# A change to a kernel

A Trainium2 kernel in raw Bass. Each change is traced through the code before it is run; then its result is given, and at the end why.

## The inputs

From the reference program:

~~~python
D_MODEL = 1024
BATCH = 1
SEQ = 256
DEPTH = 2
CTX_LEN = 256
GRID_W = 64
GLA_HEADS = 4
GLA_KEY = D_MODEL // 2
GLA_VAL = D_MODEL
GLA_DK = GLA_KEY // GLA_HEADS
GLA_DV = GLA_VAL // GLA_HEADS
GLA_GATE_RANK = 16
GLA_TAU = 16.0
GLA_CHUNK = 64
MLA_HEADS = D_MODEL // 128
MLA_Q_RANK = 3 * D_MODEL // 8
MLA_KV_RANK = D_MODEL // 4
MLA_NOPE = 128
MLA_ROPE = 64
MLA_V = 128
MLA_SCALE = (MLA_NOPE + MLA_ROPE) ** -0.5
ROPE_F = MLA_ROPE // 4
ROPE_BASE = 10000.0
Q_BLOCK = 128
CONV_CH = D_MODEL
CONV_WIDTH = 31
D_FF = 128 * ((8 * D_MODEL // 3 + 127) // 128)
FFN_CONV_WIDTH = 3
DN_ALPHA = (2.0 * DEPTH) ** 0.25
DN_BETA = (8.0 * DEPTH) ** -0.25
NORM_EPS = 1e-6
IN_SPLITS = (GLA_KEY, GLA_KEY, GLA_VAL, GLA_VAL, GLA_GATE_RANK, GLA_GATE_RANK,
             MLA_Q_RANK, MLA_KV_RANK, MLA_ROPE, 2 * CONV_CH, 3 * D_MODEL)
N_IN = sum(IN_SPLITS)
N_MIXERS = 4
HEAD_DIM = 64
N_HEADS = D_MODEL // HEAD_DIM
ROT_DIM = HEAD_DIM // 4
ROPE_THETA = 500000.0
N_HEADS_DIL = 8
def setup_inputs(seed=0):
    out = dict(first_inputs(seed))
    for name, value in second_inputs(seed + 1).items():
        if name != "x":
            out[name + "_2"] = value
    return out
def setup_inputs(seed=0):
    import zlib
    import numpy as np
    out = dict(_drawn_inputs(seed))
    spreads = {}
    factors = {'ctx': 7.696,
     'c_ctx': 4.781,
     'b_ada': 5.178,
     'b_in': 8.0,
     'gla_wa_f': 8.0,
     'gla_ba_f': 8.0,
     'gla_wa_b': 8.0,
     'gla_ba_b': 8.0,
     'gla_norm_g': 8.0,
     'mla_q_norm': 8.0,
     'mla_kv_norm': 8.0,
     'mla_wuq': 8.0,
     'mla_wukv': 3.214,
     'mla_wo': 2.933,
     'conv_db': 8.0,
     'conv_ln_g': 8.0,
     'conv_ln_b': 8.0,
     'ffn_db': 8.0,
     'g_ple_2': 7.563}
    for name, (base, spread) in spreads.items():
        noise = np.random.default_rng([zlib.crc32(name.encode()), seed]).standard_normal(out[name].shape)
        drawn = base * np.exp(spread * noise) if base else spread * noise
        out[name] = __import__('jax').numpy.asarray(drawn.astype(out[name].dtype))
    for name, factor in factors.items():
        out[name] = (out[name] * factor).astype(out[name].dtype)
    return out
~~~

## The kernel

This version passes the check below. Parts that the changes do not touch are left out, as marked.

~~~python
import math
from contextlib import ExitStack
import numpy as np
import concourse.bass as bass
from concourse import mybir
F32 = mybir.dt.float32
F32R = mybir.dt.float32r
U8 = mybir.dt.uint8
I32 = mybir.dt.int32
ALU = mybir.AluOpType
ACT = mybir.ActivationFunctionType
AX = mybir.AxisListType.X
P = 128
D = 1024
KD = D // P
# ... lines 16 to 18 left out
RING = 3
# ... lines 20 to 38 left out
def shape_constants():
    i = np.arange(P)
    cols, at = ([], []), {}
    def add(name, m, late=0):
        at[name] = (late, sum(c.shape[1] for c in cols[late]), m.shape[1])
# ... lines 44 to 67 left out
    masks = []
    for s in LEVELS:
        same = (i[:, None] // (2 * s)) == (i[None, :] // (2 * s))
        late = (i // s) % 2 == 1
        masks += [same & ~late[:, None] & late[None, :], same & late[:, None] & ~late[None, :]]
# ... lines 73 to 83 left out
    return (np.concatenate(cols[0], 1), np.concatenate(cols[1], 1),
            np.concatenate(masks, 1).astype(np.float32), at)
def vector_rows(a):
# ... lines 87 to 89 left out
    for l in range(2):
# ... lines 91 to 96 left out
        out.append((f"bkr{l}", b[C_KR:C_KR + 64].rearrange("(r p) -> r p", p=64)))
        for name, key in (("ada", "b_ada"), ("baf", "gla_ba_f"), ("bab", "gla_ba_b"), ("gn", "gla_norm_g"),
# ... lines 99 to 107 left out
class Plan:
    def __init__(self):
# ... lines 110 to 112 left out
        self.strand, self.pool, self.turn = "gemm", None, {}
        self.on("gemm", *range(BANKS))
        self.first, self.count, self.chunk0 = {}, {}, {}
        self.units, self.unit_at, self.split_after = [], {}, {}
        self.narrow, self.narrow_done, self.narrow_first, self.narrow_after = [], [], {}, {}
    def on(self, strand, *pool):
        self.strand, self.pool = strand, pool
        self.turn.setdefault(pool, 0)
# ... lines 121 to 124 left out
    def place(self, t):
        self.signals[self.strand] += 1
        b = self.pool[self.turn[self.pool] % len(self.pool)]
        self.turn[self.pool] += 1
        self.used[b] += 1
        self.tile_at[t], self.tile_bank[t], self.tile_use[t] = (self.strand, self.signals[self.strand]), b, self.used[b]
    def tiles(self, name, n):
        self.reserve(name, n)
        for j in range(n):
            self.place(self.first[name] + j)
    def gemm(self, name, chunks, split=lambda i: False, after=lambda j: None, done=0, total=0):
        if not done:
            self.reserve(name, total or sum(ends for _, ends in chunks))
            self.chunk0[name] = len(self.chunk_at)
# ... lines 139 to 157 left out
    def narrow_gemm(self, name, chunks, tiles_of):
        self.narrow_first[name] = len(self.narrow)
        self.reserve(name, sum(sum(ends) for _, ends in chunks))
        self.chunk0[name], t = len(self.chunk_at), self.first[name]
# ... lines 162 to 182 left out
def build(nc, a, consts, late_consts, masks, const_at, out):
# ... lines 184 to 186 left out
    def new(name, shape, at, dt=F32):
        size = (int(np.prod(shape[1:])) * (1 if dt == U8 else 4) + 63) // 64 * 64
        assert at + size <= limit, (name, at + size - limit)
        return nc.alloc_sbuf_tensor_at(name, list(shape), dt, offset=at), at + size
# ... lines 191 to 197 left out
    groups, where, r0 = [], {}, 0
    for name, ap in rows:
        where[name] = r0
        n, did = ap.shape[0], 0
        while did < n:
            k = min(n - did, P - r0 % P)
            groups.append((name, did, k, r0))
            did, r0 = did + k, r0 + k
    NG = (r0 + P - 1) // P
    X, AH, AL, WH, WL, b_at = area(
        base, ("resid", [P, KD, 512]), ("operand_a_hi", [P, KD, 512], F32R), ("operand_a_lo", [P, KD, 512], F32R),
        ("weights_hi", [P, 2, KD, P], F32R), ("weights_lo", [P, 2, KD, P], F32R))
    AF, _ = area(base + KD * 2048, ("operand_a", [P, KD, 512]))
    B, g_at = area(b_at, ("operand_b", [P, KD, 512]))
    G, at = area(g_at, ("merged", [P, KD, 512]))
    RAW, CN, MK, VEC, MOD, CT, SC, RSC, GR, ST, TA, td_at = area(
        at, ("wring", [P, RING, CHUNK]), ("consts", [P, consts.shape[1]]), ("level_masks", [P, masks.shape[1]], U8),
        ("vectors", [P, NG * P]), ("mod", [P, 2, 48, 2]), ("c_cols", [P, 2, KD]), ("silu_c", [P, KD, 2]), ("row_scale", [P, 4]),
        ("gate_rank", [P, 512]), ("stats", [P, 2, 4]), ("tmp_act", [P, 4, 512]))
    TD, t_at = area(td_at, ("tmp_dve", [P, 4, 512]))
    UP, s_at = area(t_at, ("ffn_up", [P, 4, 2, SEQ + 2]))
    WA, BV, _ = area(t_at, ("gate_w", [P, 1024]), ("v_bias", [P, D]))
    SS, _ = area(t_at, ("gla_state", [P, 2, 4, DV]))
    PB, PT, _ = area(t_at, ("probs", [P, 2, 512]), ("probs_t", [P, 2, 512]))
    VS, _ = area(b_at, ("vector_rows", [P, NG, P]))
    AR, _ = area(td_at - 8192 - 64 - 2048, ("mod_rows", [P, 4, P]))
    XT, _ = area(g_at, ("token_rows", [P, 4, D]))
    V, _ = area(g_at, ("gla_v", [P, 4, D]))
    Q, K, CF, CB, AT, E, _ = area(
        s_at, ("gla_q", [P, 4, 512]), ("gla_k", [P, 4, 512]), ("gla_cf", [P, 4, 512]), ("gla_cb", [P, 4, 512]),
        ("gla_att", [P, 2, 4, SEQ]), ("gla_e", [P, 2, 4, SEQ]))
    KT, _ = area(s_at + 4 * 8192, ("gla_kt", [P, 2, 2, 512]))
    CV, SQC, _ = area(base + KD * 4096, ("conv_out", [P, KD, 512]), ("conv_sq", [P, KD, 512]))
    HP, _ = area(base + KD * 6144, ("conv_in", [P, HPS, 2, SEQ + 2 * HALF]))
    QRT, _ = area(base + KD * 6144, ("mla_qr", [P, 4, 512]))
    E2, _ = area(td_at, ("gla_e_more", [P, 2, 4, SEQ]))
    QN, KN, KR, VM, _ = area(s_at, ("mla_qn", [P, MH, 512]), ("mla_kn", [P, MH, 512]), ("mla_kr", [P, 512]),
                             ("mla_v", [P, 4, D]))
    QR = [QRT[:, i, :] for i in range(4)]
    CQ, _ = area(s_at, ("latents", [P, 5, 512]))
    CQS, _ = area(s_at + KD * 2048, ("latent_squares", [P, 5, 512]))
    SQB, _ = area(b_at, ("squares_b", [P, KD, 512]))
    SQG, _ = area(g_at, ("squares_g", [P, KD, 512]))
    H2, _ = area(s_at, ("ffn_h", [P, FT1, 512]))
    H2N, _ = area(s_at, ("ffn_h_split", [P, FT1, 512], F32R))
    QK, V2, C2, PTK, P2, CS, SN, _ = area(
        s_at, ("b2_qk", [P, 24, SEQ]), ("b2_v", [P, 2, 1536]), ("late_consts", [P, late_consts.shape[1]]),
        ("ple_t", [P, 2, SEQ]), ("ple_rows", [P, 2, SEQ]), ("b2_cos", [P, SEQ]), ("b2_sin", [P, SEQ]))
    HN, _ = area(s_at, ("ff_h", [P, 16, 512], F32R))
    Y, SQ2, _ = area(g_at, ("b2_y", [P, KD, SEQ]), ("b2_sq", [P, KD, SEQ]))
    PW, _ = area(b_at + KD * 1024, ("ple_add", [P, KD, SEQ]))
    B2, _ = area(b_at, ("b2_operand", [P, KD, SEQ]))
    ZS, _ = area(td_at - 8192, ("stick_z", [P, 2, 2, 384]))
    LF, _ = area(td_at, ("stick_failures", [P, 2, 2, 384]))
    XS, _ = area(t_at, ("stick_arg", [P, 2, 2, 384]))
    PD, _ = area(t_at, ("dil_probs", [P, 2, 768]))
    PDT, _ = area(g_at, ("dil_probs_t", [P, 2, 768]))
    NH, NL, _ = area(base + KD * 4096, ("narrow_hi", [P, 4, KD, P], F32R), ("narrow_lo", [P, 4, KD, P], F32R))
    AN, _ = area(base + KD * 2048, ("operand_narrow", [P, KD, 512], F32R))
# ... lines 257 to 261 left out
    def low_made(v):
        return (ev("narrow_lo_pool") if low_on_pool(v) else ev("narrow_lo"),
                sum(low_on_pool(i) == low_on_pool(v) for i in range(v + 1)))
# ... lines 265 to 267 left out
    def vec(name, m=0, n=1):
        return VEC[:, where[name] + m:where[name] + m + n]
    pl = Plan()
    def cols_chunk(w, c0, n=256):
        kt = w.shape[0] // P
# ... lines 273 to 280 left out
        pl.gemm(name, [(cols_chunk(w, c0), ends) for c0 in c0s], lambda i: split)
    def deep_phase(name, w, per):
        kt = w.shape[0] // P
# ... lines 284 to 294 left out
    def ada_half(l, b, h):
        w = W["w_ada"][l].rearrange("(t p) n -> p t n", p=P)[:, :, b * 512:(b + 1) * 512]
        pl.gemm(f"ada{l}.{b}" if h else f"ada{l}.{b}.0", [([((0, 4, 512), w[:, 4 * h:4 * h + 4, :])], h)])
    ada_late = [(0, b) for b in range(4, 12)] + [(1, b) for b in range(12)]
    ada_planned = [0]
    def ada_due(k, spare):
        return k < 3 * len(ada_late) and (not spare or k % 3 == 2)
    def ada_slot(spare=False):
        k = ada_planned[0]
        if not ada_due(k, spare):
            return
        ada_planned[0] += 1
        pool = pl.pool
        pl.on("gemm", 3)
        if k % 3 < 2:
            ada_half(*ada_late[k // 3], k % 3)
        else:
            pl.tiles("adat{}.{}".format(*ada_late[k // 3]), 1)
        pl.on("gemm", *pool)
# ... lines 314 to 321 stand in the diff
    steps = [(s, d) for s in [P] + LEVELS for d in range(2)]
    window = {}
    for l in range(2):
        win = W["w_in"][l]
        window[l] = [[] for _ in range(16 * len(sets[l]))]
        gap = 2 * len(sets[l])
        for m in range(KD):
            window[l][gap * m + 1 - l].append(("a", m))
            window[l][gap * m + 2 - l].insert(0, ("g", m))
        if l == 0:
            for n in range(3, 32, 6):
                window[0][n] = [("ada",), ("ada",)] + window[0][n]
                window[0][n + 3].append(("ada",))
    mixer_gemm, mixer_side = {0: (0, 1, 2), 1: (0, 1, 2, 3)}, (4, 5, 6, 7)
    def gla_tiles(l):
        pl.on("side", *mixer_side)
        for c0 in sets[l]:
# ... lines 339 to 343 left out
    def window_tiles(l):
        win = W["w_in"][l].rearrange("(t p) n -> p t n", p=P)
        for items in window[l]:
            for what, *of in items:
                pl.on("gemm", *mixer_gemm[l])
                if what == "ada":
# ... lines 350 to 494 left out
    pe_done = {"gemm": nc.alloc_semaphore("pe_done"), "side": nc.alloc_semaphore("side_done")}
    bank_free = [nc.alloc_semaphore(f"bank_free{b}") for b in range(BANKS)]
    ring_in = [nc.alloc_semaphore(f"ring_in{s}") for s in range(RING)]
    events = {}
    def ev(name):
        if name not in events:
            events[name] = nc.alloc_semaphore(name)
        return events[name]
    def done(t):
        strand, count = pl.tile_at[t]
        return pe_done[strand], count
    def made(t):
        return pe_done[pl.tile_at[t][0]], 1
    def freed(t):
        return bank_free[pl.tile_bank[t]], pl.tile_use[t]
    def free(t):
        return bank_free[pl.tile_bank[t]], 1
    def bank(t, n0=0, n1=512):
        return PS[:, pl.tile_bank[t], n0:n1]
# ... lines 514 to 516 left out
    def slot(n):
        return RAW[:, n % RING, :]
# ... lines 519 to 523 left out
            return w[:, 0:KD * P].rearrange("p (t n) -> p t n", n=P)[:, :, 64 * spec[1]:64 * spec[1] + 64]
        if spec[0] == "uq":
            return w[:, 0:3 * 384].rearrange("p (t n) -> p t n", n=384)[:, :, P * spec[1]:P * spec[1] + P]
        if spec[0] == "uqr":
            return w[:, 0:3 * 384].rearrange("p (t n) -> p t n", n=384)[:, :, 256 + 64 * spec[1]:320 + 64 * spec[1]]
        if spec[0] == "ukv":
            return w[:, 1024 * spec[1]:1024 * spec[1] + 1024].rearrange("p (h c) -> p h c", c=P)
        _, kt, n = spec
        return w[:, 0:kt * n].rearrange("p (t n) -> p t n", n=n)
    ring_count, per_slot = [], [0] * RING
    for n, loads in enumerate(pl.loads):
        per_slot[n % RING] += 16 * len(loads)
        ring_count.append(per_slot[n % RING])
    def toks(l):
        return 512 if l == 0 else 256
    def segs(l):
# ... lines 540 to 546 stand in the diff
    def value_tile(name, m):
        return F[f"{name}.{m // 2 * 2 + 1}"] + m % 2
    def level_e(n):
        return (E if n % 4 < 2 else E2)[:, n % 2, :, :]
    assert ada_planned[0] == 3 * len(ada_late)
    def mla_fillers(l):
        tiles = [("co", q) for q in range(2, 16)] + [("mo", m) for m in range(KD)]
        n_units = 16 * len(sets[l])
        return [tiles[len(tiles) * u // n_units:len(tiles) * (u + 1) // n_units] for u in range(n_units)]
    def due(l, n):
        def items(step, what):
            return [item for item in window[l][step] if item[0] == what] if 0 <= step < len(window[l]) else []
        return items(n - 2, "ada") + items(n - (2 if l else 3), "g")
    def due_late(l):
        return [item for n in range(3) for item in due(l, len(window[l]) + n)]
    core = ExitStack()
    block = core.enter_context(nc.Block())
    @block.sync
    def _(sp):
        for i, c in enumerate((a["c"][0], a["c_ctx"])):
            sp.dma_start(CT[:, i, :], c.rearrange("(t p) -> p t", p=P), allow_slow_non_contiguous=True).then_inc(ev("c_in"), 16)
# ... lines 568 to 577 stand in the diff
                        sp.wait_ge(*done(pl.last("down0")))
                    sp.wait_ge(ev("zeroed"), l + 1)
                    sp.dma_start(WA[0:16, 0:512], a["gla_wa_f"][l]).then_inc(ev("gate_w_in"), 16)
                    sp.dma_start(WA[16:32, 512:1024], a["gla_wa_b"][l]).then_inc(ev("gate_w_in"), 16)
                    sp.dma_start(BV[:, :], a["b_in"][l, C_V:C_V + D].partition_broadcast(P))\
                        .then_inc(ev("v_bias_in"), 16)
            if n == pl.chunk0["sqk"] + RING:
                sp.wait_ge(*done(pl.last("ln2_1")))
                sp.dma_start(C2[:, :], late_consts).then_inc(ev("late_in"), 16)
                sp.dma_start(CS[:, :].bitcast(I32), a["positions_2"][0].partition_broadcast(P))\
                    .then_inc(ev("late_in"), 16)
            for l in range(2):
                if n == (pl.chunk0["sqk"] + RING if l == 0 else pl.chunk0["ffin1.0"]):
                    if l:
                        sp.wait_ge(*done(F["pt0"]))
                    for t in range(2):
                        sp.dma_start(P2[:, t, :], a["p_2"][l, 0, t * P:(t + 1) * P, :]).then_inc(ev("ple_in"), 16)
        for n, loads in enumerate(pl.loads):
            small_loads(n)
            if n >= RING:
                if n - RING in pl.split_after:
                    sp.wait_ge(ev("w_lo"), pl.split_after[n - RING])
                elif n - RING in pl.narrow_after:
                    for v in range(pl.narrow_after[n - RING] - 2, pl.narrow_after[n - RING]):
                        sp.wait_ge(*low_made(v))
                else:
                    sp.wait_ge(pe_done["gemm"], pl.chunk_at[n - RING])
            for spec, src in loads:
                sp.dma_start(part(n, spec), src).then_inc(ring_in[n % RING], 16)
        for t in range(2):
            for h in range(2):
                sp.wait_ge(*freed(F["xout"] + 2 * t + h))
            sp.dma_start(out[0, t * P:(t + 1) * P, :], XT[:, t, :]).then_inc(ev("stored"), 16)
        sp.wait_ge(ev("stored"), 32)
# ... lines 612 to 616 left out
            return c, w[:, :, j * P:(j + 1) * P], KD
        half = (kt + 1) // 2
        return c, w[:, j * half:min(j * half + half, kt), :], min(half, kt - j * half)
    def narrow_near(v, u):
        return v < len(pl.narrow) and pl.narrow[v][0] < pl.narrow[u][0] + RING
    def unit(u):
        _, c, j = pl.units[u]
        spec = pl.loads[c][0][0]
        if spec[0] == "half":
            return c, slot(c)[:, 0:KD * P].rearrange("p (t n) -> p t n", n=P)
        return c, part(c, spec)[:, :, j * P:(j + 1) * P]
    @block.gpsimd
    def _(pool):
        pool.memset(VS[:, :, :], 0.0).then_inc(ev("rows_zeroed"), 1)
        pool.memset(RSC[:, :], EPS).then_inc(ev("eps_set"), 1)
# ... lines 632 to 638 stand in the diff
                               SRC[name][did:did + k, :]).then_inc(ev("rows_in"), 16)
        for u in range(len(pl.units)):
            c, w = unit(u)
            pool.wait_ge(ev("w_hi"), u + 1)
            pool.tensor_tensor(WL[:, u % 2, :, :], w, WH[:, u % 2, :, :].bitcast(F32),
                               ALU.subtract).then_inc(ev("w_lo"), 1)
        pool.wait_ge(*done(pl.last("down0")))
        pool.memset(WA[0:32, :], 0.0).then_inc(ev("zeroed"), 1)
        for v in range(len(pl.narrow)):
            if low_on_pool(v):
                _, w, kn = narrow_weights(v)
                pool.wait_ge(ev("narrow_hi"), v + 1)
                pool.tensor_tensor(NL[:, v % 4, 0:kn, :], w, NH[:, v % 4, 0:kn, :].bitcast(F32),
                                   ALU.subtract).then_inc(ev("narrow_lo_pool"), 1)
    @block.tensor
    def _(pe):
# ... lines 655 to 657 left out
        def arrived(n):
            pe.wait_ge(ring_in[n % RING], ring_count[n])
# ... lines 660 to 676 left out
        def cols_a(name, n, skip=0):
# ... lines 678 to 680 left out
            for t in range(F[name] + skip, F[name] + N[name]):
                parts(t, n, None)
        def first_tiles(n, ready, *names):
            tiles = []
            for name, count in names:
                c = pl.chunk0[name]
# ... lines 687 to 707 left out
        def cols(name, kt, opnd, n, ready=None, after=lambda i: None, skip=0):
            c, t, seen = pl.chunk0[name] + skip // 2, F[name] + skip, 0
# ... lines 710 to 726 left out
        def rows_of(name, tokens):
            if F[name] in pl.unit_at:
                for t in range(F[name], F[name] + N[name]):
                    parts(t, 0, None, tokens)
                return
            c, t = pl.chunk0[name], F[name]
# ... lines 733 to 762 left out
        def narrow_cols(name, ready=None, add=None):
# ... lines 764 to 775 left out
            for i in range(N[name]):
# ... lines 777 to 794 left out
        def narrow_rows(name):
            for i in range(N[name]):
# ... lines 797 to 841 left out
        def deep(name, kt, per, opnd, n, ready):
            c, t = pl.chunk0[name], F[name]
# ... lines 844 to 857 left out
        def branch(name, opnd, n, ready, halves=range(KD)):
            for half in halves:
                gate = half % 2 == 0
                c, t = pl.chunk0[f"{name}.{half}"], F[f"{name}.{half}"]
# ... lines 862 to 889 left out
        def turn(t, pairs):
            start_tile(t)
            for i, src in enumerate(pairs):
                mm = pe.transpose(bank(t, i * P, i * P + P), src, cn("ident"))
            mm.then_inc(*made(t))
        opnd_a, opnd_b = [0], [0]
        def a_ready():
            n0 = opnd_a[0]
            opnd_a[0] += KD
            return lambda k: pe.wait_ge(ev("operand_a"), n0 + k + 1)
        def b_ready(n=KD):
            n0 = opnd_b[0]
            opnd_b[0] += n
            return lambda k: pe.wait_ge(ev("operand_b"), n0 + k + 1)
        def counter(name, n):
            n0 = counters.get(name, 0)
            counters[name] = n0 + n
            return lambda k: pe.wait_ge(ev(name), n0 + k + 1)
        counters = {}
        pe.wait_ge(ev("silu_c"), 2)
        def ada(l, b, h):
            c, t = pl.chunk0[f"ada{l}.{b}" if h else f"ada{l}.{b}.0"], F[f"ada{l}.{b}"]
            if h == 0:
                start_tile(t)
            arrived(c)
            w = part(c, (0, 4, 512))
            for k in range(4):
                for j in range(4):
                    mm = pe.matmul(bank(t, 0, P)[32 * j:32 * j + 2, :], SC[:, 4 * h + k, :],
                                   w[:, k, j * P:(j + 1) * P], start=h + k == 0, stop=4 * h + k == KD - 1)
            mm.then_inc(*made(t))
        def ada_turn(l, b):
            t = F[f"adat{l}.{b}"]
            start_tile(t)
            pe.wait_ge(*freed(F[f"ada{l}.{b}"]))
            pe.transpose(bank(t, 0, P), AR[:, b % 4, :], cn("ident")).then_inc(*made(t))
        ada_done = [0]
        def ada_slot(spare=False):
            k = ada_done[0]
            if not ada_due(k, spare):
                return
            ada_done[0] += 1
            if k % 3 < 2:
                ada(*ada_late[k // 3], k % 3)
# ... lines 934 to 950 stand in the diff
                c0, i = sets[l][n_step // 16], n_step % 16
                s, d = STEPS[i]
                if i == 0:
                    t = F[f"ga{l}.{c0}.qk"]
                    for b in range(2):
                        start_tile(t + b)
                        for h in range(4):
                            blk = slice(c0 + b * P, c0 + b * P + P)
                            mm = pe.matmul(bank(t + b, h * P, h * P + P), K[:, h, blk], Q[:, h, blk],
                                           start=True, stop=True)
                        mm.then_inc(*made(t + b))
                e_step[0] += 1
                pe.wait_ge(ev("decayed"), e_step[0])
                e = level_e(n_step)
                t = F[f"ga{l}.{c0}.{i}"]
# ... lines 966 to 984 left out
                for i in ["qk", *range(16)]:
                    for t in range(N[f"ga{l}.{c0}.{i}"]):
# ... lines 987 to 1010 left out
        def mla(l):
# ... lines 1012 to 1024 left out
            for u in range(n_units):
# ... lines 1026 to 1028 left out
                turn(F[f"m{l}.t{u}"], [PB[:, u % 2, j * P:(j + 1) * P] for j in range(nk // P)])
# ... lines 1030 to 1039 left out
        for l in range(2):
# ... lines 1041 to 1053 left out
            for d in range(2):
                for tok in range(2):
                    turn(F[f"kt{l}"] + 2 * d + tok, [E[:, d, h, tok * P:(tok + 1) * P] for h in range(4)])
# ... lines 1057 to 1073 left out
            for n_step, _ in enumerate(gla(l)):
                for what, *of in window[l][n_step]:
                    if what == "ada":
                        ada_slot()
                    else:
                        m, half = of[0], what == "g"
                        t = F[f"conv{l}.{m}"] + half
                        arrived(pl.chunk0[f"conv{l}.{m}"])
                        start_tile(t)
                        w = part(pl.chunk0[f"conv{l}.{m}"], ("pair", half))
# ... lines 1084 to 1086 left out
            for j in range(4):
                c, t = pl.chunk0[f"r{l}.{j}"], F[f"r{l}.{j}"]
# ... lines 1089 to 1112 left out
            c, t = pl.chunk0[f"uq{l}"], F[f"uq{l}"]
# ... lines 1114 to 1130 left out
            c, t = pl.chunk0[f"ukv{l}"], F[f"ukv{l}"]
# ... lines 1132 to 1151 left out
            for i in list(range(N[f"uq{l}"])):
# ... lines 1153 to 1178 left out
        for l in range(2):
            if l == 0:
# ... lines 1181 to 1185 left out
                for i in range(N["sv"]):
# ... lines 1187 to 1228 left out
            else:
# ... lines 1230 to 1242 left out
                for i in range(N["dv"]):
# ... lines 1244 to 1269 left out
                for u in range(17):
                    if u < 16:
                        counter("probs", 1)(0)
                        for jt in range(u % 2 + 1):
                            turn(F[f"d.t{u}"] + jt,
# ... lines 1275 to 1289 left out
            turn(F[f"pt{l}"], [P2[:, tok, j * P:(j + 1) * P] for j in range(2) for tok in range(2)])
            c, t = pl.chunk0[f"pw{l}"], F[f"pw{l}"]
# ... lines 1292 to 1302 left out
        for t in range(2):
            for h in range(2):
                turn(F["xout"] + 2 * t + h, [X[:, 4 * h + m, t * P:(t + 1) * P] for m in range(4)])
# ... lines 1306 to 1317 left out
    def _(act):
        def op(dst, src, f, inc, **kw):
            act.activation(dst, src, f, **kw).then_inc(*inc)
        n_own, n_root = [0], [0]
        def own(dst, src, f, **kw):
            n_own[0] += 1
            act.activation(dst, src, f, **kw).then_inc(ev("act_chain"), 1)
            act.wait_ge(ev("act_chain"), n_own[0])
# ... lines 1326 to 1330 left out
        def split(u):
# ... lines 1332 to 1334 left out
            act.wait_ge(ring_in[c % RING], ring_count[c])
            if u >= 2:
                act.wait_ge(*done(pl.units[u - 2][0]))
            op(WH[:, u % 2, :, :], w, ACT.Copy, (ev("w_hi"), 1))
        def product(t):
            if t in pl.unit_at:
# ... lines 1341 to 1343 left out
                if n_split[0] == u + 1 < len(pl.units) and pl.units[u + 1][1] < pl.units[u][1] + RING:
# ... lines 1345 to 1347 left out
        def narrow(u, more=3):
            while n_narrow[0] <= u + more and narrow_near(n_narrow[0], u):
# ... lines 1350 to 1352 left out
                act.wait_ge(ring_in[c % RING], ring_count[c])
                if v >= 4:
                    act.wait_ge(pe_done["gemm"], pl.narrow_done[v - 4])
                op(NH[:, v % 4, 0:kn, :], w, ACT.Copy, (ev("narrow_hi"), 1))
        def square(m):
            op(SQ2[:, m, :], X[:, m, 0:SEQ], ACT.Square, (ev("squares"), 1))
        def high(g, m):
            op(AN[:, m, 0:SEQ], X[:, m, 0:SEQ], ACT.Copy, (ev("n_hi"), 1), scale=vec(g, m))
# ... lines 1361 to 1373 left out
        def ahead(t):
# ... lines 1375 to 1377 left out
            if n_split[0] == u < len(pl.units) and pl.units[u][1] < pl.units[u - 2][1] + RING:
                split(u)
        def modulated(dst, l, what, m, n_segs):
            for s in range(n_segs):
                i = slice(s * SEQ, (s + 1) * SEQ)
                ins = act.activation(dst[:, i], X[:, m, i], ACT.Identity, scale=mod(l, what + 1, m, s),
# ... lines 1384 to 1391 left out
        def operand_split(l):
            hi = AN[:, :, 0:SEQ] if l else AH
            def one(m):
# ... lines 1395 to 1400 left out
                op(hi[:, m, :], TD[:, m % 2, 0:toks(l)], ACT.Copy, (ev("a_hi"), 1))
            return one
        def gates(name, l, off, n, keep=False):
            for m in range(KD):
# ... lines 1405 to 1408 left out
                op(CV[:, m, 0:n] if keep else TA[:, 2 + m % 2, 0:n], bank(t, 0, n), ACT.Sigmoid, free(t), bias=vec(f"bbg{l}", off + m))
                yield
        def residual(name, l, what, n, sq, old, meanwhile={}):
            def square(m):
# ... lines 1413 to 1415 left out
                op(sq[:, m, 0:n], X[:, m, 0:n], ACT.Square, (ev("resid_sq"), 1))
            for m in range(KD):
# ... lines 1418 to 1423 left out
                for s in segs(l):
                    i = slice(s * SEQ, (s + 1) * SEQ)
                    ins = act.activation(TA[:, m % 2, i], bank(t, s * SEQ, (s + 1) * SEQ), ACT.Copy,
                                         scale=mod(l, what, m, s))
                ins.then_inc(*free(t))
                if m:
                    square(m - 1)
            square(KD - 1)
            x_sum[0] += KD
        def scaled(l, g, b, n, then):
            root(TD[:, 3, 0:n])
            for m in range(KD):
                act.wait_ge(ev("normed"), normed[0] + 1)
                op(X[:, m, 0:n], X[:, m, 0:n], ACT.Identity, (ev("x_ready"), 1), scale=vec(f"{g}{l}", m),
                   bias=vec(f"{b}{l}", m))
                normed[0] += 1
                act.wait_ge(ev("x_ready"), normed[0])
                then(m)
        x_sum, normed, probs_u, e_n, st_n = [0], [0], [0], [0], [0]
# ... lines 1443 to 1448 stand in the diff
            if b >= 4:
                act.wait_ge(*done(F[f"adat{l}.{b - 4}"]))
            elif l:
                act.wait_ge(*done(F[f"adat0.{8 + b}"]))
            for j in range(4):
                r = slice(32 * j, 32 * j + 2)
                ins = act.activation(AR[r, b % 4, :], bank(t, 0, P)[r, :], ACT.Copy)
            ins.then_inc(*free(t))
        def run(gen):
            for _ in gen:
                pass
        ada_seen = [0]
        def ada_slot(spare=False):
            k = ada_seen[0]
            if not ada_due(k, spare):
# ... lines 1464 to 1471 left out
        def gla_item(l, what, of):
            if what == "ada":
                ada_slot()
            elif what == "g":
# ... lines 1476 to 1482 left out
                op(HP[:, m % HPS, 0:n // SEQ, HALF:HALF + SEQ], bank(t, 0, n).rearrange("p (s n) -> p s n", n=SEQ),
                   ACT.Sigmoid, free(t), bias=vec(f"bcg{l}", m))
        def gla(l):
# ... lines 1486 to 1493 left out
            for n_step in range(n_steps):
# ... lines 1495 to 1498 left out
                if i == 0:
                    for b in range(2):
                        act.wait_ge(*done(ga + b))
                        op(AT[:, b, :, b * P:(b + 1) * P], bank(ga + b).rearrange("p (h i) -> p h i", h=4), ACT.Copy,
# ... lines 1503 to 1505 left out
                if 1 <= i <= 2:
                    t = F[f"ga{l}.{c0}.{i - 1}"]
                    act.wait_ge(*done(t))
                    op(AT[:, 0, :, P:2 * P] if i == 1 else AT[:, 1, :, 0:P],
                       bank(t).rearrange("p (h i) -> p h i", h=4), ACT.Copy, free(t))
                if i == 15 and c0 == 0:
                    for d, cum in enumerate((CF, CB)):
                        act.wait_ge(*done(pl.last(f"ga{l}.{c0}.{12 + d}")))
                        op(E[:, d, :, :], cum[:, :, 0:SEQ], ACT.Exp, (ev("end_exp"), 1), scale=1.0 / TAU)
                yield
                if i < 15:
                    continue
                for h in range(4):
                    t = F[f"go{l}.{c0}"] + h
                    act.wait_ge(*done(t))
                    if h == 0:
                        act.wait_ge(*freed(F[f"z{l}"] + 7))
                        if l == 0 and c0 == 0:
                            act.wait_ge(ev("gla_normed"), 2)
                    act.activation(B[:, 2 * h:2 * h + 2, c0:c0 + SEQ], bank(t).rearrange("p (e i) -> p e i", e=2),
                                   ACT.Copy)
# ... lines 1527 to 1537 stand in the diff
                t = F[f"z{l}"] + m
                act.wait_ge(*done(t))
                if m >= 2:
                    act.wait_ge(*freed(t - 2))
                ta = TA[:, m % 2, :]
                own(ta, bank(t), ACT.Abs, bias=vec(f"baf{l}" if m < 4 else f"bab{l}", m % 4))
                own(ta, ta, ACT.Exp, scale=-1.0)
                op(ta, ta, ACT.Ln, (ev("softplus"), 1), bias=1.0)
            for d in range(2):
                act.wait_ge(ev("state_diff"), st_n[0] + 1)
                st_n[0] += 1
                op(E[:, d, :, :], E[:, d, :, :], ACT.Exp, (ev("state_exp"), 1), scale=1.0 / TAU)
            for i in range(4):
                t = F[f"kt{l}"] + i
                act.wait_ge(*done(t))
                op(KT[:, i // 2, i % 2, :], bank(t), ACT.Copy, free(t))
            act.wait_ge(*freed(pl.last(f"v{l}")))
            for i in range(4):
                t = F[f"st{l}"] + i
                act.wait_ge(*done(t))
                op(SS[:, i // 2, 2 * (i % 2):2 * (i % 2) + 2, :], bank(t).rearrange("p (h e) -> p h e", h=2),
                   ACT.Copy, free(t))
# ... lines 1560 to 1565 left out
            for m in range(KD):
# ... lines 1567 to 1572 left out
                act.activation(TA[:, m % 2, 0:n], bank(t, 0, n), ACT.Sigmoid,
                               bias=vec(f"br{l}", m)).then_inc(ev("r_sig"), 1)
# ... lines 1575 to 1582 left out
            def latent(m):
                t = F[f"cq{l}"] + m if m < 3 else F[f"ckv{l}"] + m - 3
                nn = n if m < 3 else 512
                b = vec(f"bcq{l}", m) if m < 3 else vec(f"bckv{l}", m - 3)
# ... lines 1587 to 1603 left out
            def conv_sigmoid(m):
# ... lines 1605 to 1607 left out
                op(TA[:, m % 2, 0:n], CV[:, m, 0:n], ACT.Sigmoid, (ev("conv_sig"), 1), scale=vec(f"clg{l}", m),
                   bias=vec(f"clb{l}", m))
            for i in range(12):
# ... lines 1611 to 1614 left out
                op(dst, bank(t, 0, n), ACT.Copy, free(t))
# ... lines 1616 to 1619 left out
            for i in range(16):
# ... lines 1621 to 1623 left out
                op(dst, bank(t), ACT.Copy, free(t))
# ... lines 1625 to 1644 left out
            for u in range(n_units):
# ... lines 1646 to 1650 left out
                op(PT[:, u % 2, 0:nk], bank(t, 0, nk), ACT.Copy, free(t))
# ... lines 1652 to 1673 left out
            def first_tap(m, half):
                if m >= 2:
                    act.wait_ge(ev("ffn_h") if half else ev("ffn_gated"), FT1 + m - 1 if half else m - 1)
                op(TD[:, 2 * (m % 2) + half, 0:SEQ], UP[:, 2 * half + m % 2, 0, 0:SEQ], ACT.Identity,
                   (ev("first_tap"), 1), scale=vec("fdw1", half * FT1 + m), bias=vec("fdb1", half * FT1 + m))
            def hidden_high(m):
                act.wait_ge(ev("ffn_full"), m + 1)
                op(H2N[:, m, 0:SEQ], TD[:, 2 * (m % 2) + 1, 0:SEQ], ACT.Copy, (ev("ffn_hi"), 1))
            for i in range(2 * FT1):
# ... lines 1683 to 1690 left out
                op(UP[:, 2 * half + m % 2, 0:len(segs(l)), 1:1 + SEQ],
                   bank(t, 0, n).rearrange("p (s n) -> p s n", n=SEQ), ACT.Copy, free(t))
# ... lines 1693 to 1712 left out
        def rows_scaled(name):
            for i in range(N[name]):
# ... lines 1715 to 1717 left out
                for k in range(2):
                    ins = act.activation(V2[:, k, i * 256:(i + 1) * 256], bank(t, k * 256, k * 256 + 256), ACT.Copy,
                                         scale=RSC[:, k:k + 1])
                ins.then_inc(*free(t))
        for l in range(2):
            def updated(m):
                act.wait_ge(ev("resid2"), resid2[0] + m + 1)
            if l == 0:
# ... lines 1726 to 1747 left out
                op(RSC[:, 0:2], bank(t, 0, 2), ACT.Copy, free(t))
# ... lines 1749 to 1765 left out
            else:
                deviation2(RS, F["mpre1"])
                for i in range(24):
# ... lines 1769 to 1771 left out
                    op(QK[:, i, :], bank(t, 0, SEQ), ACT.Copy, free(t))
                t = F["rc1"]
                act.wait_ge(*done(t))
                op(RSC[:, 0:2], bank(t, 0, 2), ACT.Copy, free(t))
# ... lines 1776 to 1785 left out
                for u in range(16):
                    if u < 15:
                        dexp(u + 1)
                    for jt in range(u % 2 + 1):
# ... lines 1790 to 1793 left out
                        op(PDT[:, u % 2, jt * 384:(jt + 1) * 384], bank(t, 0, 384), ACT.Copy, free(t))
            ahead2 = {5: 0, 6: 1, 7: 3}
            for m in range(KD):
# ... lines 1797 to 1806 left out
                op(Y[:, m, :], bank(t, 0, SEQ), ACT.Copy, free(t))
# ... lines 1808 to 1810 left out
            for h in range(2):
                for m in range(16):
# ... lines 1813 to 1816 left out
                    op(HN[:, m, 0:SEQ], TD[:, 2 + m % 2, 0:SEQ], ACT.Copy, (ev("ff_hi"), 1))
                def both(m):
# ... lines 1819 to 1822 left out
                    else:
# ... lines 1824 to 1827 left out
                        op(Y[:, m, :], bank(t, 0, SEQ), ACT.Copy, free(t))
# ... lines 1829 to 1837 left out
            op(PTK[:, :, :], bank(t).rearrange("p (k n) -> p k n", k=2), ACT.Copy, free(t))
            for m in range(KD):
                t = F[f"pw{l}"] + m
                act.wait_ge(*done(t))
                op(PW[:, m, :], bank(t, 0, SEQ), ACT.Copy, free(t))
# ... lines 1843 to 1865 left out
        for i in range(4):
            t = F["xout"] + i
            act.wait_ge(*done(t))
            op(XT[:, i // 2, i % 2 * 512:i % 2 * 512 + 512], bank(t), ACT.Copy, free(t))
    @block.vector
    def _(dve):
        n_own = [0]
        def own(ins):
            n_own[0] += 1
            ins.then_inc(ev("dve_chain"), 1)
            dve.wait_ge(ev("dve_chain"), n_own[0])
        tt, stt, ts = dve.tensor_tensor, dve.scalar_tensor_tensor, dve.tensor_scalar
        def operand_a():
            for m in range(KD):
                dve.wait_ge(*freed(F["xin"] + m))
                for s in range(2):
                    i = slice(s * SEQ, (s + 1) * SEQ)
                    ins = ts(AF[:, m, i], X[:, m, i], mod(0, 1, m, s), mod(0, 0, m, s), ALU.mult, ALU.add)
# ... lines 1884 to 1944 left out
        def residual(name, n, sq, meanwhile=lambda m: None):
# ... lines 1946 to 1954 left out
            for m in range(KD):
# ... lines 1956 to 1959 left out
                stt(X[:, m, 0:n], X[:, m, 0:n], ALPHA, TA[:, m % 2, 0:n], ALU.mult, ALU.add)\
                    .then_inc(ev("resid_sum"), 1)
                dve.wait_ge(ev("resid_sum"), r_sum[0])
                if m:
                    ins = tt(TD[:, 0, 0:n], X[:, 0, 0:n] if m == 1 else TD[:, 0, 0:n], X[:, m, 0:n], ALU.add)
# ... lines 1965 to 1971 left out
        def layer_norm(t, n, then=lambda m: None):
            def centred(m):
                own(tt(X[:, m, 0:n], X[:, m, 0:n], TD[:, 2, 0:n], ALU.subtract))
# ... lines 1975 to 1978 left out
            for m in range(KD):
                if m >= 2:
                    centred(m)
                tt(X[:, m, 0:n], X[:, m, 0:n], TD[:, 3, 0:n], ALU.mult).then_inc(ev("normed"), 1)
                if m >= 2:
                    then(m - 2)
            then(KD - 2)
            then(KD - 1)
        def rotate(t, x, cos, sin, event, k):
            dve.wait_ge(*done(t))
            tt(TD[:, k, 0:SEQ], bank(t, 0, SEQ), sin, ALU.mult).then_inc(*free(t))
            own(tt(x, x, cos, ALU.mult))
            dve.wait_ge(*freed(t))
            tt(x, x, TD[:, k, 0:SEQ], ALU.add).then_inc(ev(event), 1)
        def run(gen):
            for _ in gen:
                pass
        merged, n_root, n_dev = [0], [0], [0]
# ... lines 1997 to 2004 stand in the diff
            dve.wait_ge(*done(t))
            dve.tensor_copy(VEC[:, i * 512:i * 512 + w], bank(t, 0, w)).then_inc(*free(t))
        def ada_mod(l, b):
            t = F[f"adat{l}.{b}"]
            dst = MOD[:, l, 4 * b:4 * b + 4, :]
            dve.wait_ge(*done(t))
            tt(dst, bank(t, 0, P).rearrange("p (m s) -> p m s", s=32)[:, :, 0:2],
               vec(f"ada{l}", 4 * b, 4).unsqueeze(2).broadcast_to([P, 4, 2]), ALU.add).then_inc(*free(t))
            dve.wait_ge(*freed(t))
            if b in (2, 3, 8, 9):
                own(ts(dst, dst, 1.0, None, ALU.add))
        ada_seen = [0]
        def ada_slot(spare=False):
            k = ada_seen[0]
            if not ada_due(k, spare):
                return
            ada_seen[0] += 1
            if k % 3 == 2:
                ada_mod(*ada_late[k // 3])
        for b in range(4):
            ada_mod(0, b)
        e_n, st_n, p_n = [0], [0], [0]
        for l in range(2):
            n = toks(l)
# ... lines 2029 to 2034 stand in the diff
               ALU.add).then_inc(*free(t))
            def keys(m0, m1):
                for m in range(m0, m1):
                    t = F[f"k{l}"] + m
                    dve.wait_ge(*done(t))
                    ts(K[:, m, :], bank(t), vec(f"bk{l}", m), None, ALU.add).then_inc(*free(t))
            keys(0, 2 * l)
            for m in range(8):
                t = F[f"z{l}"] + m
                b = vec(f"baf{l}" if m < 4 else f"bab{l}", m % 4)
                dve.wait_ge(*done(t))
                dve.wait_ge(ev("softplus"), 8 * l + m + 1)
                own(ts(TD[:, 0, :], bank(t), b, 0.0, ALU.add, ALU.min))
                cum = (CF if m < 4 else CB)[:, m % 4, :]
                for s in range(2):
# ... lines 2050 to 2066 left out
            for m in range(4):
                t = F[f"q{l}"] + m
                dve.wait_ge(*done(t))
                ts(Q[:, m, 0:n], bank(t, 0, n), vec(f"bq{l}", m), DK ** -0.5, ALU.add, ALU.mult).then_inc(*free(t))
# ... lines 2071 to 2089 left out
            def taps():
                for m in range(KD):
                    dst = CV[:, m, 0:n].rearrange("p (s n) -> p s n", n=SEQ)
                    for k in range(TAPS):
                        src = HP[:, m % HPS, 0:ns, k:k + SEQ]
                        w = vec(f"cdw{l}", k * KD + m)
                        if k == 0:
                            dve.wait_ge(*freed(F[f"conv{l}.{m}"]))
                            own(ts(dst, src, w, vec(f"cdb{l}", m), ALU.mult, ALU.add))
# ... lines 2099 to 2109 left out
            def conv_in(m):
# ... lines 2111 to 2113 left out
                stt(x, bank(t, 0, n).rearrange("p (s n) -> p s n", n=SEQ), vec(f"bca{l}", m), x, ALU.add,
# ... lines 2115 to 2137 left out
            def pick(c0, i):
# ... lines 2139 to 2141 left out
                for b in range(2):
# ... lines 2143 to 2149 left out
                    mask = MK[:, mi * P:(mi + 1) * P]
# ... lines 2151 to 2171 left out
            for n_step in range(n_steps):
# ... lines 2173 to 2183 left out
                for what, *of in due(l, n_step):
                    if what == "g":
                        conv_in(*of)
                    elif what == "ada":
# ... lines 2188 to 2204 left out
            for m in range(KD):
# ... lines 2206 to 2208 left out
                stt(TD[:, 0, 0:n], bank(t, 0, n), vec(f"br{l}", m), TA[:, m % 2, 0:n], ALU.add,
# ... lines 2210 to 2213 left out
                stt(B[:, m, 0:n], TD[:, 0, 0:n], vec(f"gn{l}", m), B[:, m, 0:n], ALU.mult,
# ... lines 2215 to 2231 left out
            ts(KR[:, :], bank(t), vec(f"bkr{l}"), None, ALU.add).then_inc(*free(t))
            for i, (m0, m1, nn, name) in enumerate(((0, 3, n, "qn"), (3, 5, 512, "kvn"))):
                rms(F[f"cs{l}"] + i, nn, P * (m1 - m0), TD[:, 0, 0:nn])
                for m in range(m0, m1):
                    stt(B[:, m, 0:nn], CQ[:, m, 0:nn], vec(f"{name}{l}", m - m0), TD[:, 0, 0:nn], ALU.mult,
# ... lines 2237 to 2242 left out
            for m in range(KD):
                dve.wait_ge(ev("conv_norm"), KD * l + m + 1)
                dve.wait_ge(ev("conv_sig"), KD * l + m + 1)
                own(ts(CV[:, m, 0:n], CV[:, m, 0:n], vec(f"clg{l}", m), vec(f"clb{l}", m), ALU.mult, ALU.add))
# ... lines 2247 to 2303 left out
            for m in range(FT1):
# ... lines 2305 to 2308 left out
                for half in range(2):
# ... lines 2310 to 2316 left out
                    else:
                        dve.wait_ge(*freed(t))
                        own(ts(dst, u[:, :, 0:SEQ], vec(f"fdw{l}", i), vec(f"fdb{l}", i), ALU.mult, ALU.add))
                    own(stt(dst, u[:, :, 1:1 + SEQ], vec(f"fdw{l}", 2 * FT1 + i), dst, ALU.mult, ALU.add))
                    stt(dst, u[:, :, 2:2 + SEQ], vec(f"fdw{l}", 4 * FT1 + i), dst, ALU.mult,
# ... lines 2322 to 2349 left out
        def operand2(g, m):
            n_low[0] += 1
            dve.wait_ge(ev("n_hi"), n_low[0])
            stt(AN[:, m, SEQ:512], X[:, m, 0:SEQ], vec(g, m), AN[:, m, 0:SEQ].bitcast(F32), ALU.mult,
# ... lines 2354 to 2359 left out
        def post(t, name, g, g2):
            dve.wait_ge(*freed(t))
            own(dve.reciprocal(RSP, RSP))
            for m in range(KD + 1):
                if m < KD:
                    dve.wait_ge(*freed(F[name] + m))
                    own(stt(TD[:, m % 2, 0:SEQ], Y[:, m, :], vec(g, m), RSP, ALU.mult, ALU.mult))
                    resid2[0] += 1
                    tt(X[:, m, 0:SEQ], X[:, m, 0:SEQ], TD[:, m % 2, 0:SEQ], ALU.add).then_inc(ev("resid2"), 1)
# ... lines 2369 to 2371 left out
        for l in range(2):
# ... lines 2373 to 2381 left out
            if l == 0:
# ... lines 2383 to 2412 left out
                for i in range(N["sv"]):
# ... lines 2414 to 2442 left out
            else:
# ... lines 2444 to 2456 left out
                for i in range(N["dv"]):
# ... lines 2458 to 2528 left out
            def add_row(m):
# ... lines 2530 to 2533 left out
                tt(X[:, m, 0:SEQ], X[:, m, 0:SEQ], TD[:, m % 2, 0:SEQ], ALU.add).then_inc(ev("resid2"), 1)
# ... lines 2535 to 2552 left out
def kernel(**inputs):
# ... lines 2554 to 2558 left out
    early, late, masks, const_at = shape_constants()
    arrays, aps = {}, {}
    for name in [*_INS, "early_consts", "late_consts", "level_masks"]:
        v = {"early_consts": early, "late_consts": late, "level_masks": masks}.get(name)
        v = _np.ascontiguousarray(inputs[name] if v is None else v)
        arrays[f"in_{name}_dram"] = v
        aps[name] = nc.dram_tensor(f"in_{name}_dram", v.shape, _mybir.dt.from_np(v.dtype), kind="ExternalInput").ap()
# ... lines 2566 to 2569 left out
~~~

## The check

Each version is built for the chip and then run in the instruction-level simulator with its race detector on. The run must end, and the outputs must be finite and agree with the reference within bounds. A version can fail by a data race, a semaphore race, a deadlock, NaN or inf, wrong values, a read of memory that it has not written, or a refusal by the build. The simulator fills memory that was never written with NaN and refuses most reads of bytes that still belong to an earlier tile. The race detector takes semaphore waits and drains, with what follows from them, as order. Queue order serves between TensorE's matmuls and transposes, except in the row-tile case below; on another engine it does not order a compute instruction's write after an earlier compute instruction's read, whatever the distance. It also counts as data races, when nothing orders them, two engines on one PSUM bank and 32-partition quadrant, reads included; two matmuls from different row tiles of one tiling mode into one bank and quadrant; and two Pool instructions in which different Q7 cores both read or both write the same 16 partitions, the cores being counted from each operand's start partition. A wait on an engine's compute instruction covers its earlier compute instructions. Most reads of SBUF or PSUM bytes last written under another tensor's name are refused, padding included.

## Change 1, to the kernel above

~~~diff
--- before.py
+++ after.py
@@ -314,8 +314,9 @@
     for b in range(4):
         for h in range(2):
             ada_half(0, b, h)
+        if b == 1:
+            pl.tiles("xin", KD)
     pl.tiles("vec", (NG + 3) // 4)
-    pl.tiles("xin", KD)
     for b in range(4):
         pl.tiles(f"adat0.{b}", 1)
     sets = {0: [256, 0], 1: [0]}
@@ -540,7 +541,7 @@
         return range(2 if l == 0 else 1)
     F, N = pl.first, pl.count
     SRC = dict(rows)
-    n_rows = sum(2 if g[0][:3] == "bkr" else 1 for g in groups)
+    n_rows = [sum(2 if g[0][:3] == "bkr" else 1 for g in groups[i::2]) for i in range(2)]
     STEPS = steps
     def gate_tile(name, m):
         return F[f"{name}.{m // 2 * 2}"] + m % 2
@@ -568,10 +569,11 @@
         def small_loads(n):
             if n == RING:
                 sp.dma_start(CN[:, :], consts).then_inc(ev("consts_in"), 16)
-                sp.dma_start(TD.rearrange("p a n -> p (a n)")[:, 0:masks.shape[1]], masks).then_inc(ev("masks_in"), 16)
                 for t in range(2):
                     sp.dma_start(XT[:, t, :], a["x"][0, t * P:(t + 1) * P, :]).then_inc(ev("tokens_in"), 16)
                     sp.dma_start(XT[:, 2 + t, :], a["ctx"][0, t * P:(t + 1) * P, :]).then_inc(ev("tokens_in"), 16)
+            if n == pl.chunk0["gr0"] + 1:
+                sp.dma_start(TD.rearrange("p a n -> p (a n)")[:, 0:masks.shape[1]], masks).then_inc(ev("masks_in"), 16)
             for l in range(2):
                 if n == pl.chunk0[f"gr{l}"]:
                     if l:
@@ -632,7 +634,7 @@
         pool.memset(WA[0:32, :], 0.0).then_inc(ev("zeroed"), 1)
         pool.memset(AR[:, :, :], 0.0).then_inc(ev("mod_zeroed"), 1)
         pool.wait_ge(ev("rows_zeroed"), 1)
-        for name, did, k, r in groups:
+        for name, did, k, r in groups[0::2]:
             w = SRC[name].shape[1]
             for rep in range(2 if name[:3] == "bkr" else 1):
                 pool.dma_start(VS[r % P:r % P + k, r // P, rep * w:rep * w + w],
@@ -934,17 +936,21 @@
             else:
                 ada_turn(*ada_late[k // 3])
         for b in range(4):
-            for h in range(2):
-                ada(0, b, h)
-        pe.wait_ge(ev("consts_in"), 16)
-        pe.wait_ge(ev("rows_in"), 16 * n_rows)
-        for i in range(N["vec"]):
-            turn(F["vec"] + i, [VS[:, g, :] for g in range(4 * i, min(4 * i + 4, NG))])
-        pe.wait_ge(ev("tokens_in"), 64)
-        for m in range(KD):
-            turn(F["xin"] + m, [XT[:, t, m * P:(m + 1) * P] for t in range(4)])
-        for b in range(4):
-            ada_turn(0, b)
+            ada(0, b, 0)
+            if b == 1:
+                pe.wait_ge(ev("consts_in"), 16)
+                pe.wait_ge(ev("tokens_in"), 64)
+                for m in range(KD):
+                    turn(F["xin"] + m, [XT[:, t, m * P:(m + 1) * P] for t in range(4)])
+            if b == 3:
+                pe.wait_ge(ev("rows_in"), 16 * n_rows[0])
+                pe.wait_ge(ev("rows_in_act"), 16 * n_rows[1])
+                for i in range(N["vec"]):
+                    turn(F["vec"] + i, [VS[:, g, :] for g in range(4 * i, min(4 * i + 4, NG))])
+                for e in range(3):
+                    ada_turn(0, e)
+            ada(0, b, 1)
+        ada_turn(0, 3)
         e_step = [0]
         def gla(l):
             for n_step in range(16 * len(sets[l])):
@@ -1443,6 +1449,12 @@
         for i in range(2):
             act.wait_ge(ev("c_in"), 32)
             op(TA[:, i, 0:KD], CT[:, i, :], ACT.Sigmoid, (ev("sigmoid_c"), 1))
+        act.wait_ge(ev("rows_zeroed"), 1)
+        for name, did, k, r in groups[1::2]:
+            w = SRC[name].shape[1]
+            for again in range(2 if name[:3] == "bkr" else 1):
+                act.dma_start(VS[r % P:r % P + k, r // P, again * w:again * w + w],
+                              SRC[name][did:did + k, :]).then_inc(ev("rows_in_act"), 16)
         def ada_rows(l, b):
             t = F[f"ada{l}.{b}"]
             act.wait_ge(*done(t))
@@ -1527,11 +1539,12 @@
                     op(TA[:, h, :], bank(t), ACT.Square, free(t))
         act.wait_ge(ev("mod_zeroed"), 1)
         for b in range(4):
+            if b == 1:
+                for i in range(KD):
+                    t = F["xin"] + i
+                    act.wait_ge(*done(t))
+                    op(X[:, i, :], bank(t), ACT.Copy, free(t))
             ada_rows(0, b)
-        for i in range(KD):
-            t = F["xin"] + i
-            act.wait_ge(*done(t))
-            op(X[:, i, :], bank(t), ACT.Copy, free(t))
         for l in range(2):
             n = toks(l)
             for m in range(8):
@@ -1997,8 +2010,6 @@
         for i in range(2):
             dve.wait_ge(ev("sigmoid_c"), i + 1)
             tt(SC[:, :, i], CT[:, i, :], TA[:, i, 0:KD], ALU.mult).then_inc(ev("silu_c"), 1)
-        dve.wait_ge(ev("masks_in"), 16)
-        own(dve.tensor_copy(MK[:, :], TD.rearrange("p a n -> p (a n)")[:, 0:masks.shape[1]]))
         for i in range(N["vec"]):
             t = F["vec"] + i
             w = min(4, NG - 4 * i) * P
@@ -2029,6 +2040,8 @@
             assert l == 0 or ada_seen[0] == 3 * len(ada_late)
             if l == 0:
                 operand_a()
+                dve.wait_ge(ev("masks_in"), 16)
+                own(dve.tensor_copy(MK[:, :], TD.rearrange("p a n -> p (a n)")[:, 0:masks.shape[1]]))
             t = F[f"gr{l}"]
             dve.wait_ge(*done(t))
             ts(GR[0:32, :], bank(t)[0:32, :], VEC[0:32, where[f"bgr{l}"]:where[f"bgr{l}"] + 1], None,
~~~

### Trace

1. The hunks in order.
 - Plan: `pl.tiles("xin", KD)` moves from after `vec` to after both halves of ada b=1. It touches tile banks, `tile_use` and the `pe_done["gemm"]` counts.
 - `n_rows` becomes a pair of counts, one for each parity of `groups`.
 - SP: the masks load into TD moves from n == RING to `chunk0["gr0"] + 1`, with `masks_in`.
 - Pool: row loads shrink to `groups[0::2]`, into VS, with `rows_in`.
 - PE: `ada(0,b,0)`, then for b=1 the xin turns, for b=3 the vec turns and three `ada_turn`s, then `ada(0,b,1)`; `ada_turn(0,3)` is last.
 - ACT: DMAs of `groups[1::2]` into VS, with the new semaphore `rows_in_act`.
 - ACT: the X copies move ahead of `ada_rows(0,1)`.
 - DVE: the MK copy leaves the start, and comes back after `operand_a()`.

2. Row counts. With entries alternating, even groups go to Pool and odd ones to ACT. A `bkr` group gives two DMAs in both loops, and `sum(... groups[i::2])` counts two for it. PE waits for `16 * n_rows[0]` on `rows_in` and `16 * n_rows[1]` on `rows_in_act`. Both are full totals, so no partial completion is accepted. The two `bkr` copies write columns 0:w and w:2w. The counts agree.

3. Are the ACT row DMAs ordered behind the zeroing of VS? ACT executes `act.wait_ge(ev("rows_zeroed"), 1)`, and Pool increments that on the memset of VS. The HWDGE copy is plain, with no cast. PE reads VS only after both totals. This closes.

4. Masks. SP now issues them for n = gr0+1, and DVE waits `masks_in >= 16` before copying TD to MK. The `own` wait follows the copy, so later TD writes by DVE come after it. The removed early wait had held back vec evacuation; vec itself does not read MK. The first printed mask user, `pick`, is in the GLA steps and later on the same engine. The body of `operand_a` past its first `ts` is left out, so a use of TD there cannot be ruled out. The printed `ts` writes AF only.

5. Bank numbers. The initial pool is `range(BANKS)`. The constant is left out, but PSUM has eight banks and `mixer_side` goes up to bank 7, so eight are taken. `place` gives ada0.0 bank 0 and ada0.1 bank 1. The h=0 chunks end no tile. Then xin0..xin7 get banks 2, 3, 4, 5, 6, 7, 0, 1. Thus xin6 is the second use of bank 0 and xin7 the second use of bank 1. Then ada0.2 takes bank 2 and ada0.3 bank 3.

6. PE by hand. The sequence is `ada(0,0,0)`, `ada(0,0,1)`, `ada(0,1,0)`, xin0..xin7, `ada(0,1,1)`. Each half signals through `mm.then_inc(*made(t))`, so each half has to have a place in the plan's count: planned signals are 1, 2 for ada0.0, 3, 4 for ada0.1 and 5..12 for xin. The gemm body that counts the h=0 chunk is left out, but one signal is issued for each half. The emitted order gives 3 after `ada(0,1,0)`, 4 for xin0, 5 for xin1, and 10 for xin6.

7. Question: does xin get its banks? xin0..xin5 use fresh banks. xin6 needs bank 0 free once. ACT's first trip `ada_rows(0,0)` waits for done = 2 and then increments `bank_free[0]`, so xin6 proceeds. xin7 needs bank 1 free once. The body of `start_tile` is left out, but `freed`/`bank_free` and `tile_use` are the printed hand-back of a bank, and no other printed wait in `turn` protects one. Bank 1's first release is the `ins.then_inc(*free(t))` in `ada_rows(0,1)`.

8. ACT by hand. After `ada_rows(0,0)`, at b=1 it enters `for i in range(KD)` over all eight xin tiles, before calling `ada_rows(0, b)`. Copy i waits for done = 5+i. With PE stopped before xin7 the count is 10: copies 0..5 pass, and copy 6 waits for 11. PE waits for ACT's `ada_rows(0,1)`, which comes after copy 7, and copy 7 waits for 12. Neither can advance.

9. Can another engine break the cycle? `pe_done["gemm"]` is raised by PE only. The release of ada0.1 is on ACT only. Row and token DMAs, and Pool and DVE work, raise neither. Even with `ada(0,1,1)` issued before the xin turns, ACT would still demand xin7 before releasing bank 1. So the cycle does not depend on the shifted counts.

10. The shifted counts have a second consequence. Chunk 3 is `ada(0,1,1)` in ring slot 0. Chunk 6 goes to the same slot and SP waits for `chunk_at[3]`, planned as 4. That value is now reached by xin0, before PE has executed `arrived(3)` or read slot 0. SP can therefore issue chunk 6 over slot 0. The Trainium skill's DMA page says two DMAs on one queue are not ordered in completion, so the two writes of slot 0 have no order between them. This is a real unordered pair, reachable before the stall.

11. The same mistake recurs at b=3. vec and adat tiles are planned after both halves of ada0.3, but PE issues them before `ada(0,3,1)`, so `done(F["vec"])` would be met early. The run does not reach that point.

12. Two faults stand. The bank cycle, PE at xin7 against ACT at the xin copies, holds on every schedule and stops the kernel in its prologue. The early ring reuse could be reported as a data race first if the detector names the overlapping DMA writes as they are issued. The forecast is a deadlock over bank 1, with the race on slot 0 as the alternative.

Verdict before the run: it deadlocks (chance of passing: 3 in 100).

### Result

The version failed with a data race.

~~~text
RaceCondition: Single-core race (core 0)
WRITE(wring_57) without proper synchronization with prior op WRITE(wring_57) that updates ring_in0 to 32, but this WRITE only waited on ring_in0 >= 16. Both are SDMA packets (numbered per (queue, engine) ring, over the whole run, in the order their producers registered them): prior is packets on HWDGE queue of SP (qSPDynamicHW) engines 0,1,2,3,4,5,6,7,8,9,10,11,12,13,14,15 (#10 on engine 0); current is packets on HWDGE queue of SP (qSPDynamicHW) engines 0,1,2,3,4,5,6,7,8,9,10,11,12,13,14,15 (#13 on engine 0): same ring (engine 0), but no packet from #10 up to (not including) #13 carries DMB or [cut]
Prior Instruction I-135 :  SP DMACopy wait:S[pe_done]>=1 out=[dt.float32@wring_57_set:[[6144, 128], [512, 4], [1, 512]]] in=[dt.float32@in_w_ada_dram_set+3146240:[[6144, 128], [786432, 4], [1, 512]]] queue=qSPDynamicHW mode=Copy oob_is_err=True cce_op=AluOpType.bypass single_packet=False ant_dge_precooked=True  update:S[ring_in0]+=16
Current Instruction I-141 :  SP DMACopy wait:S[pe_done]>=4 out=[dt.float32@wring_57_set:[[6144, 128], [512, 4], [1, 512]]] in=[dt.float32@in_w_ada_dram_set+1536:[[6144, 128], [786432, 4], [1, 512]]] queue=qSPDynamicHW mode=Copy oob_is_err=True cce_op=AluOpType.bypass single_packet=False ant_dge_precooked=True  update:S[ring_in0]+=16
~~~

## Trying a fix

Step 10 found it: I-135 and I-141 are chunks 3 and 6 on `ring_in0`, and `pe_done` 4 comes from xin0. PE must follow the plan; the same slip at b=3 (step 11) and the bank 1 cycle (steps 7 and 8) need mending too.

~~~diff
--- before.py
+++ after.py
@@ -938,4 +938,5 @@
         for b in range(4):
             ada(0, b, 0)
+            ada(0, b, 1)
             if b == 1:
                 pe.wait_ge(ev("consts_in"), 16)
@@ -950,5 +951,4 @@
                 for e in range(3):
                     ada_turn(0, e)
-            ada(0, b, 1)
         ada_turn(0, 3)
         e_step = [0]
@@ -1540,4 +1540,5 @@
         act.wait_ge(ev("mod_zeroed"), 1)
         for b in range(4):
+            ada_rows(0, b)
             if b == 1:
                 for i in range(KD):
@@ -1545,5 +1546,4 @@
                     act.wait_ge(*done(t))
                     op(X[:, i, :], bank(t), ACT.Copy, free(t))
-            ada_rows(0, b)
         for l in range(2):
             n = toks(l)
~~~

The fourth `pe_done` signal is again `ada(0,1,1)`, which waited for chunk 3 and read slot 0, so chunk 6 is ordered behind both. ACT frees bank 1 in `ada_rows(0,1)` before copying xin, so xin7 can start; ada0.2 then waits for the xin0 copy in bank 2. The vec and adat counts match too. The remaining risk is the later masks load into TD and left-out users of it, which the first fault may have hidden. Chance of passing: 84 in 100.

The patched version failed with a data race.

~~~text
RaceCondition: Single-core race (core 0)
READ(vectors_60) without proper synchronization with prior op WRITE(vectors_60) which is DVE instruction #3, but this READ is only synchronized with DVE instructions through #2.
Prior Instruction I-19797 : DVE TensorCopy wait:S[pe_done]>=17 out=[dt.float32@vectors_60_set:[[1408, 128], [1, 512]]] in=[dt.float32@banks_set+2048:[[4096, 128], [1, 512]]]  update:S[bank_free4]++1
Current Instruction I-19803 : DVE TensorTensor wait:S[pe_done]>=20 out=[dt.float32@mod_61_set:[[192, 128], [1, 8]]] in=[dt.float32@banks_set+3584:[[4096, 128], [32, 4], [1, 2]], dt.float32@vectors_60_set+63:[[1408, 128], [1, 4], [0, 2]]] op=AluOpType.add  update:S[bank_free7]++1
~~~

### A second try, on top of the first

The first fault is gone; the run shows another that it hid. I-19797 is the first copy into `VEC`, DVE #3, and I-19803 is `ada_mod(0, 0)`, which reads `VEC` from column 63 and waits only for `pe_done` 20. Both are on DVE, whose queue order is not enough. Before the change, vec sat in banks 4 to 6 and xin, planned behind it, reused them, so PE likely waited in `start_tile` for the vec copies before the adat turn. Moving `pl.tiles("xin", KD)` ahead set this off: adat0.0 is in bank 7, behind xin5, which ACT frees. A repair has to make DVE wait for its vec copies. The wait belongs before `ada_mod`; on the last vec tile it covers the earlier copies. Later `ada_mod` calls follow the `freed(t)` wait of the first.

~~~diff
--- before.py
+++ after.py
@@ -2016,4 +2016,5 @@
             dve.wait_ge(*done(t))
             dve.tensor_copy(VEC[:, i * 512:i * 512 + w], bank(t, 0, w)).then_inc(*free(t))
+        dve.wait_ge(*freed(F["vec"] + N["vec"] - 1))
         def ada_mod(l, b):
             t = F[f"adat{l}.{b}"]
~~~

The width of 1408 gives 11 groups and three vec tiles, in banks 4, 5 and 6. The new wait asks for bank 6's second release: the first is ACT's xin4 copy, the second DVE's own last vec copy just issued, so it cannot deadlock. Readers of `VEC` on ACT follow DVE through `operand_a` and PE. What can still fail is another order that the old xin placement or the early masks copy supplied. Chance of passing: 84 in 100.

The patched version passed the check.

The passing run confirms planned issue order for b=1 and b=3, and the wait that puts `ada_mod(0, 0)` behind the `VEC` copies. It proves no single hunk, and no chip ran it. The patch cures both races, but gives up PE's xin turns between the halves of b=1, and the vec turns and three `ada_turn`s between those of b=3. The guess about `start_tile`, marked likely, rests on its left-out body.

## Why change 1 failed

A ring slot may be rewritten only once its previous load has landed and been read. For the ada chunks SP takes both from `sp.wait_ge(pe_done["gemm"], pl.chunk_at[n - RING])`, which holds only while planned and emitted signals agree. Before the change PE issued every ada half in planned order, and each had passed `arrived` before its signal. A chip would be harmed: the Trainium skill's DMA page says that two DMAs through one queue are not ordered in their writes, and chunk 3 has not been read when its slot is rewritten.

The second rule is that DVE queue order does not place a read after an earlier write; a wait or an explicit drain has to. The Trainium skill's Vector engine page says that one intervening DVE op also removed the stale read it measured. Here two more vec copies stand between, so harm on a chip is not shown for this pair.

The trace in hindsight. Step 12 went wrong. Step 10 had the reported pair exactly, but step 12 demoted it with "could be reported as a data race first if the detector names the overlapping DMA writes". Steps 6 and 7 already held the answer: xin0 raises the count to 4, while PE stalls only at xin7. PE meets no wait on `ring_in0` among the printed lines from xin0 to xin7, so chunk 6 is released with chunk 3 unobserved.

The bank cycle of steps 7 to 9 follows from the printed placement and ACT order, and from a bank wait in `start_tile`, whose body is left out. No run reached it. The patched version removes it, since `ada_rows(0, 1)` now comes before the xin copies.

Step 11 is right that plan and issue disagree at b=3, but has the direction wrong for vec. The first vec tile is planned as count 17, one after `ada(0,3,1)`, and emitted as count 16, so `done(F["vec"])` is met late. The waits met early are those planned on `ada(0,3,1)`: the one for ada0.3, and SP's wait before it reloads the slot of chunk 7. No run tested that either.

The trace missed the second fault. Step 5 placed the banks of xin but did not carry on to vec and adat, where a tile that had followed DVE's copies now follows only copies by ACT.

To carry over. When tiles are moved between instructions that share one counted semaphore, replay the planned and the emitted increments side by side and check each ring-reuse wait against them. Then replay the bank placement, and ask which orders the old bank reuse supplied. If a hang is also found, compare the point at which each fault is reached before ranking them.
